# A change to a kernel

A Trainium2 kernel in raw Bass. Each change is traced through the code before it is run; then its result is given, and at the end why.

## The inputs

From the reference program:

~~~python
D_MODEL = 1024
BATCH = 1
SEQ = 1024
DEPTH = 1
GRID_W = 64
CTX_LEN = 256
D_MIX = D_MODEL
D_ATTN = D_MIX // 2
D_POOL = D_MIX - D_ATTN
MLA_HEADS = 4
QK_NOPE_DIM = 128
QK_ROPE_DIM = 64
QK_HEAD_DIM = QK_NOPE_DIM + QK_ROPE_DIM
V_HEAD_DIM = D_ATTN // MLA_HEADS
Q_LORA_RANK = 256
KV_LORA_RANK = 128
ROPE_AXIS_DIM = QK_ROPE_DIM // 2
ROPE_BASE = 10000.0
POOL_WINDOWS = (2, 4, 8, 16)
POOL_GROUPS = len(POOL_WINDOWS)
POOL_GROUP_DIM = D_POOL // POOL_GROUPS
Q_BLOCK = 128
NORM_EPS = 1e-6
OFF_CQ = 0
OFF_CKV = OFF_CQ + Q_LORA_RANK
OFF_KR = OFF_CKV + KV_LORA_RANK
OFF_GA = OFF_KR + QK_ROPE_DIM
OFF_PIN = OFF_GA + D_ATTN
OFF_GP = OFF_PIN + D_POOL
D_IN_PROJ = OFF_GP + D_POOL
DEPTH_2 = 2
N_EVEN = (DEPTH_2 + 1) // 2
N_ODD = DEPTH_2 // 2
CHUNK = 64
EPS = 1e-6
RET_HEADS = 4
RET_DV = D_MODEL // 2 // RET_HEADS
RET_DK = RET_DV
GLA_HEADS = 4
GLA_DV = D_MODEL // 2 // GLA_HEADS
GLA_DK = GLA_DV // 2
GLA_RANK = 16
GLA_TAU = 16.0
AB_IN = sum(AB_SIZES)
HGRN_DK = 128
def setup_inputs(seed=0):
    out = dict(first_inputs(seed))
    for name, value in second_inputs(seed + 1).items():
        if name != "x":
            out[name + "_2"] = value
    return out
def setup_inputs(seed=0):
    import zlib
    import numpy as np
    out = dict(_drawn_inputs(seed))
    spreads = {}
    factors = {'ctx': 6.634,
     'c_ctx': 3.5,
     'b_mod': 3.04,
     'q_lora_g': 8.0,
     'kv_lora_g': 6.098,
     'q_norm_g': 8.0,
     'k_norm_g': 8.0,
     'pool_scale': 2.733,
     'norm_mix_g_2': 2.807,
     'norm_ffn_g_2': 7.829,
     'final_norm_g_2': 8.098,
     'gla_b_a2_2': 3.723,
     'ret_norm_g_2': 21.721,
     'gla_norm_g_2': 8.0,
     'hgrn_lb_logits_2': 7.348,
     'hgrn_norm_g_2': 24.822}
    for name, (base, spread) in spreads.items():
        noise = np.random.default_rng([zlib.crc32(name.encode()), seed]).standard_normal(out[name].shape)
        drawn = base * np.exp(spread * noise) if base else spread * noise
        out[name] = __import__('jax').numpy.asarray(drawn.astype(out[name].dtype))
    for name, factor in factors.items():
        out[name] = (out[name] * factor).astype(out[name].dtype)
    return out
~~~

## The kernel

This version passes the check below. Parts that the changes do not touch are left out, as marked.

~~~python
import math
from contextlib import ExitStack, contextmanager
import numpy as np
import concourse.bass as bass
from concourse import mybir
P = 128
F32 = mybir.dt.float32
I32 = mybir.dt.int32
U32 = mybir.dt.uint32
ALU = mybir.AluOpType
ACT = mybir.ActivationFunctionType
AX = mybir.AxisListType
ds = bass.ds
D = 1024
T = 1024
# ... lines 16 to 18 left out
KD = D // P
# ... lines 20 to 28 left out
FF_T = D_FF // P
# ... lines 30 to 77 left out
    def at(self, off, *shape):
        n = math.prod(shape)
        ap = self.t[:, off:off + n]
        if len(shape) == 2:
            return ap.rearrange("p (a b) -> p a b", a=shape[0])
        if len(shape) == 3:
            return ap.rearrange("p (a b c) -> p a b c", a=shape[0], b=shape[1])
        return ap
# ... lines 86 to 224 left out
def front_stage(nc, g, I):
    A = g.arena
# ... lines 227 to 245 left out
    W = T + PAD
    pt, s2, s4, inv = A.at(12288, 4, W), A.at(43584, W), A.at(44624, W), A.at(45664, T)
# ... lines 248 to 263 left out
        before = [min(FILL, n + n // 2) for n in (i, i + 1)]
# ... lines 265 to 269 left out
    with stage(nc, "front", *names) as (block, cvec, rest, x0, x1, x2, x3, x4, x5, x6, x7, x8, x9, m0, m1, m2, m3, m4, m5, m6, m7, m_gate, w_l, w_ga, w_gp, w_pin,
# ... lines 271 to 273 left out
        x_in, m_in, br_out = (x0, x1, x2, x3, x4, x5, x6, x7, x8, x9), (m0, m1, m2, m3, m4, m5, m6, m7), (br0, br1)
# ... lines 275 to 690 left out
def attention_stage(nc, g, I):
    A = g.arena
# ... lines 693 to 698 left out
    ht = A.at(16384, KD, T)
# ... lines 700 to 713 left out
    with stage(nc, "attn", *names) as (block, w_in, x_in, sc, halved, neg, exped, tr_done, ev_done, pv, o_done, bt_tr, bt_taken, co_done, co_taken, xadded, root, xs_made, n_tr, n_taken, n_st, ht_in):
# ... lines 715 to 857 left out
        def _(dve):
# ... lines 859 to 887 left out
            def residual(t, n):
                dve.wait_ge(co_done, 2 * t + n + 1)
                half, own = slice(n * 512, (n + 1) * 512), g.br[:, t, n * 512:(n + 1) * 512]
# ... lines 891 to 1014 left out
def ffn_stage(nc, g, I, xt):
    A = g.arena
# ... lines 1017 to 1020 left out
    h, tmp, ht = A.at(24576, FF_T, T), A.at(47104, 4, 512), A.at(16384, KD, T)
    s1, s2, s4 = A.at(2048, 4, 512), A.at(0, 4, 512), A.at(4096, 4, 512)
    a11, a12, a21, a22 = xt[:, 0:4, 0:512], xt[:, 4:8, 0:512], xt[:, 0:4, 512:T], xt[:, 4:8, 512:T]
    s3 = a21
    t1, t2, t4 = (A.at(6144 + 512 * i, 4, P) for i in range(3))
    p1, u2, u3, g0 = (A.at(47104 + 512 * i, 512) for i in range(4))
    u1, g1 = p1, u3
# ... lines 1028 to 1031 left out
    K = FF_T // 2
    down_rows = w_down.rearrange("(k p) n -> p k n", p=P)
    PIECES = ((0, 4), (4, 8), (8, K))
    low = [A.at(10240, 4, 512), A.at(14336, 4, 512), A.at(8192, K - 8, 512)]
    high, spare = A.at(16384, K, 512), A.at(12288, 4, 512)
# ... lines 1037 to 1068 left out
    with stage(nc, "ffn", *names) as (block, w0, w1, mm, silu, hidden, s_made, t_made, pm, p1_made, g0_silu, g1_silu, taken, hid, x_low, x_high, b11, b21, b22, b12, b21_again, piece, piece_used, combined, summed, dn_done, xadded, root, xs_made, n_tr, n_taken):
# ... lines 1070 to 1225 left out
        def _(dve):
# ... lines 1227 to 1299 left out
            def add_piece(i, q, to):
                k0, k1 = PIECES[q]
                dve.wait_ge(piece, 16 * (3 * i + q + 1))
                own = low[q] if to is low else to[:, k0:k1, :]
# ... lines 1304 to 1395 left out
def mixer_zero_stage(nc, g, I):
    A = g.arena
    w = I["ab_w_in_2"].rearrange("a k n -> (a k) n")
    w_ab = I["ab_w_out_2"].rearrange("a k n -> (a k) n")
    F, H, L, HALF = 2, HEADS, NLEV - 1, P // 2
    S = L + 2
# ... lines 1402 to 1404 left out
    ht = g.ht
# ... lines 1406 to 1461 left out
    with stage(nc, "m0", *names) as (block, consts, pos_in, w0, w1, wg0, wg1, wo0, wo1, mm, v_taken, ba_taken, b_taken, zed, ln_made, la_made,
# ... lines 1463 to 1467 left out
        w_in, wg_in, wo_in, z_in = (w0, w1), (wg0, wg1), (wo0, wo1), (z_in0, z_in1)
        v_out, b_out, la_out, q_out, t_out, k_out = (vout0, vout1), (bout0, bout1), (laout0, laout1), (qout0, qout1), (tout0, tout1), (kout0, kout1, kout2)
        @block.sync
        def _(sp):
# ... lines 1472 to 1515 left out
            for s in range(24):
# ... lines 1517 to 1522 left out
                if 8 <= s < 16:
                    sp.wait_ge(rotated, s + 1)
                    sp.dma_start(z[s - 8][:, KK:KK + 512], r[s % 3]).then_inc(k_out[s % 3], 16)
                if 2 <= s < 10:
                    sp.wait_ge(tr_taken, s - 1)
                    sp.dma_start(z[s - 2][:, QT:QT + 512], qts[s % 2]).then_inc(q_out[s % 2], 16)
# ... lines 1529 to 1531 left out
                if s >= 16:
                    sp.wait_ge(v_taken, s - 8 + 1)
                    sp.dma_start(z[s - 16][:, BV:BV + 512], vs[s % 2]).then_inc(v_out[s % 2], 16)
# ... lines 1535 to 1551 left out
        def _(pe):
            def group(p, K, lhsT, rhs, rows_out=P, done=1):
                if p < 6:
                    pass
                elif p < 14:
                    pe.wait_ge(v_taken, p - 5)
# ... lines 1558 to 1565 left out
                else:
                    pe.wait_ge(v_taken, 8 + p - 43)
# ... lines 1568 to 1698 left out
            for s in range(24):
                if s % 8 == 0:
                    pe.wait_ge(w_in[s // 8 % 2], 16 * (s // 16 + 1))
# ... lines 1702 to 1704 left out
            pe.wait_ge(v_taken, 16)
# ... lines 1706 to 1751 left out
        def _(dve):
# ... lines 1753 to 1780 left out
            def logarithms(i):
                dve.wait_ge(ln_made, i + 1)
                V.scalar_tensor_tensor(ya[i % 2], ya[i % 2], 0.0, ua[i % 2], ALU.min, ALU.subtract).then_inc(la_made, 1)
# ... lines 1784 to 1793 left out
            for s in range(16):
# ... lines 1795 to 1798 left out
                V.tensor_tensor(m2.rearrange("p (a f) -> p a f", f=64), x4, g.axial[:, 1, s % 8, :].unsqueeze(1).broadcast_to([P, 8, 64]), ALU.mult).then_inc(rot_taken, 1)
                if s >= 3:
                    dve.wait_ge(turned, s - 2)
                if s >= 11:
                    dve.wait_ge(k_out[s % 3], 16 * key_stores(s - 3))
# ... lines 1804 to 1812 left out
            def differences(c, m):
# ... lines 1814 to 1818 left out
                V.tensor_tensor(right, halves(G[c % 2], s)[1], mid(c, s), ALU.subtract).then_inc(diff, 1)
# ... lines 1820 to 1846 left out
            def decays(c):
                dve.wait_ge(z_in[c % 2], 16 * (c // 2 + 1))
                for f in range(F):
                    last = V.tensor_tensor_scan(G[c % 2][:, f, :], g.ones, part(c, LA, F, P)[:, f, :], 0.0, ALU.mult, ALU.add)
                last.then_inc(g_made, 1)
                dve.drain()
                if c:
                    dve.wait_ge(trk, c)
                V.tensor_tensor(ek, G[c % 2][:, :, P - 1:P].broadcast_to([P, F, P]), G[c % 2], ALU.subtract).then_inc(ekd, 1)
# ... lines 1856 to 1858 left out
            def state_queries(c):
                dve.wait_ge(e1, c + 1)
                V.tensor_tensor(eq[c % 2], eq[c % 2], part(c, BQ, F, P), ALU.mult).then_inc(eq_made, 1)
            def update(c):
# ... lines 1863 to 1872 left out
                for f in range(F):
                    for u in range(2):
                        half, own = slice(64 * u, 64 * u + 64), slice(u * P, (u + 1) * P)
# ... lines 1876 to 1902 left out
            def take_x(t):
                dve.wait_ge(n1t, t + 1)
                V.tensor_tensor(ht[:, :, t * P:(t + 1) * P], g.ps[:, x_bank(t):x_bank(t) + 2, :].rearrange("p a (k t) -> p (a k) t", t=P), g.ffn_g[:, 0:8].unsqueeze(2).broadcast_to([P, KD, P]), ALU.mult).then_inc(ht_taken, 1)
# ... lines 1906 to 1912 left out
            for b in range(2):
                dve.wait_ge(v_out[b], 16 * 8)
                dve.wait_ge(t_out[b], 16 * 4)
            for c in range(NT + 2):
# ... lines 1917 to 1944 left out
                if c + 1 < NT:
                    decays(c + 1)
# ... lines 1947 to 1960 left out
                if c + 1 < NT:
                    state_queries(c + 1)
# ... lines 1963 to 1966 left out
        def _(act):
            def take_value(i):
                p = i if i < 8 else BVAL + i - 8
                act.wait_ge(mm, p + 1)
                if i >= 2:
                    act.wait_ge(v_out[i % 2], 16 * (i // 2))
                nc.scalar.activation(vs[i % 2], g.ps[:, p % 6, :], ACT.Copy).then_inc(v_taken, 1)
            def take_turned(s):
                act.wait_ge(turned, s + 1)
                if s < 8:
                    if s >= 2:
                        act.wait_ge(q_out[s % 2], 16 * (s // 2))
                    nc.scalar.activation(qts[s % 2], g.ps[:, 6 + s % 2, :], ACT.Copy).then_inc(tr_taken, 1)
                else:
                    if s >= 10:
                        act.wait_ge(t_out[s % 2], 16 * ((s - 8) // 2))
                    for h in range(H):
                        last = nc.scalar.activation(kts[s % 2][:, h * P:(h + 1) * P], g.ps[:, 6 + s % 2, h * P:(h + 1) * P], ACT.Copy, scale=1.0 / CHUNK_DECAY[h])
                    last.then_inc(tr_taken, 1)
            for i in range(8):
                take_value(i)
            for h in range(2):
                act.wait_ge(mm, BA + h + 1)
                nc.scalar.activation(bat[0:16, h * 512:(h + 1) * 512], g.ps[0:16, (BA + h) % 6, :], ACT.Copy).then_inc(ba_taken, 1)
            for i in range(8):
# ... lines 1992 to 1994 left out
                nc.scalar.activation(bqs[i % 2], g.ps[:, (BQK + i) % 6, :], ACT.Copy, scale=64 ** -0.5 if i < 4 else 1.0).then_inc(b_taken, 1)
                if i == 1:
                    act.wait_ge(angles, 1)
                    nc.scalar.activation(g.axial[:, 0, :, :], rc, ACT.Sin)
                    nc.scalar.activation(g.axial[:, 1, :, :], ang, ACT.Sin).then_inc(tables, 1)
# ... lines 2000 to 2008 left out
            for s in range(16):
                take_turned(s)
                if s >= 14:
                    take_value(8 + s - 14)
# ... lines 2013 to 2016 left out
            def chunk_exps(c):
                act.wait_ge(g_made, c + 1)
                if c >= 2:
                    act.wait_ge(o_done, c - 1)
                    act.wait_ge(picked, 10 * (c - 1))
                nc.scalar.activation(eg[c % 2], G[c % 2][:, :, P - 1], ACT.Exp, scale=1.0 / 16)
                nc.scalar.activation(eq[c % 2], G[c % 2], ACT.Exp, scale=1.0 / 16).then_inc(e1, 1)
                act.wait_ge(ekd, c + 1)
                nc.scalar.activation(ek, ek, ACT.Exp, scale=1.0 / 16).then_inc(ek_exp, 1)
# ... lines 2026 to 2034 left out
            for i in range(10, 16):
                take_value(i)
                if i == 12:
                    chunk_exps(0)
                if i == 13:
                    exps(0, 1)
            for b in range(3):
                act.wait_ge(k_out[b], 16 * key_stores(13 + (b + 2) % 3))
            for b in range(2):
                act.wait_ge(q_out[b], 16 * 4)
                act.wait_ge(t_out[b], 16 * 4)
            for c in range(NT + 2):
# ... lines 2047 to 2057 left out
                if now:
# ... lines 2059 to 2062 left out
                    nc.scalar.activation(kd, g.ps[:, 2 * (turn_of(c, 3) % 2), 0:256].rearrange("p (f n) -> p f n", n=P), ACT.Copy).then_inc(kd_made, 1)
                    exps(c, 3)
                if before:
# ... lines 2066 to 2068 left out
                    nc.scalar.activation(ot[:, 0:4, :], g.ps[:, 4, :].rearrange("p (f n) -> p f n", n=P), ACT.Copy, scale=norm_r)
                    nc.scalar.activation(ot[:, 4:8, :], g.ps[:, 5, :].rearrange("p (f n) -> p f n", n=P), ACT.Copy, scale=norm_g).then_inc(ot_ready, 1)
# ... lines 2071 to 2078 left out
                if c + 1 < NT:
                    chunk_exps(c + 1)
# ... lines 2081 to 2085 left out
def layer_zero(nc, g, I):
    A = g.arena
# ... lines 2088 to 2093 left out
    ffn_stage(nc, g, I, g.ht)
# ... lines 2095 to 2126 left out
def mixer_one_stage(nc, g, I):
    A = g.arena
    w = I["c_w_in_2"].rearrange("a k n -> (a k) n")
    w_c = I["c_w_out_2"].rearrange("a k n -> (a k) n")
    F, H, L, HALF = KD, KD, NLEV - 1, P // 2
    S = L + 2
    ht, wb = A.at(16384, KD, T), [A.at(8192, KD, 512), A.at(12288, KD, 512)]
# ... lines 2134 to 2148 stand in the diff
    G, Gk, eq, kc = ([A.at(26624 + 2048 * i + 1024 * b, F, P) for b in range(2)] for i in range(4))
    ek, kd = A.at(34816, F, P), A.at(35840, F, P)
    state = [A.at(36864, F, P), g.axial.rearrange("p a t r -> p (a t r)").rearrange("p (f n) -> p f n", f=F)]
    st = A.at(37888, H, P)
    kl = [A.at(38912 + 1024 * b, F, P) for b in range(2)]
# ... lines 2154 to 2177 left out
    def gate_of(n):
        return wb[0][:, :, n % 4 * P:(n % 4 + 1) * P]
    def rise_of(n):
        return wb[1][:, :, n % 4 * P:(n % 4 + 1) * P]
    def feature(m):
# ... lines 2183 to 2200 stand in the diff
            sp.dma_start(mask[:, 0:P + L * HALF], I["half_mask"]).then_inc(const_in, 16)
            sp.dma_start(norm_col, I["hgrn_norm_g_2"].rearrange("a (p n) -> (a p) n", n=1)).then_inc(const_in, 16)
            sp.dma_start(wr, I["moe_router_2"].rearrange("a (k p) e -> p (a k) e", p=P)).then_inc(const_in, 16)
            for c in range(NT):
                sp.dma_start(g.ht_dram[c].rearrange("p k t -> p k t"), ht[:, :, c * P:(c + 1) * P]).then_inc(ht_out, 16)
            sp.wait_ge(x_out, 16 * NT)
            for n in range(2):
                sp.dma_start(wv[n], blocks_of(w, 2 * D, 512)(n)).then_inc(w_in[n], 16)
            def next_columns(n):
                sp.wait_ge(pm, 7 * (n + 1))
                for b in range(2):
                    sp.dma_start(wb[b][:, :, n * P:(n + 1) * P], blocks_of(w, 512 * b + n * P, P)(0)).then_inc(w_q[n], 16)
            def store_keys(m):
                sp.wait_ge(f_taken, m + 1)
                sp.dma_start(g.lk_dram.rearrange(by_chunk)[:, :, feature(m), :], lko.rearrange("p (c t) -> p c t", t=P)).then_inc(k_out, 16)
            def store_decays(m):
                sp.wait_ge(lf_made, m + 1)
                sp.dma_start(g.lf_dram.rearrange(by_chunk)[:, :, feature(m), :], lfo.rearrange("p (c t) -> p c t", t=P)).then_inc(f_out, 16)
# ... lines 2219 to 2228 left out
            for i in range(F):
                if i == 6:
                    sp.wait_ge(pm, 7 * GROUPS)
                    sp.wait_ge(f_out, 16 * F)
                    sp.wait_ge(k_out, 16 * F)
                    sp.dma_start(lf, g.lf_dram[0].rearrange("p f t -> p (f t)")).then_inc(lf_in, 16)
                    sp.dma_start(lk, g.lk_dram[0]).then_inc(lk_in, 16)
                sp.wait_ge(q_taken, i + 1)
                sp.dma_start(g.q_dram.rearrange(by_chunk)[:, :, feature(i), :], both[i // 2 % 2][i % 2].rearrange("p (c t) -> p c t", t=P)).then_inc(q_out[i // 2 % 2], 16)
            for n in range(2):
                sp.dma_start(wg[n], blocks_of(w, 3 * D, 512)(n)).then_inc(wg_in[n], 16)
# ... lines 2240 to 2260 stand in the diff
                    sp.wait_ge(kc_made, c + 1)
                    sp.dma_start(lf, g.lf_dram[c + 1].rearrange("p f t -> p (f t)")).then_inc(lf_in, 16)
                    sp.dma_start(lk, g.lk_dram[c + 1]).then_inc(lk_in, 16)
                t = c - 2
                if t >= 0:
                    sp.wait_ge(xadded, 2 * t + 2)
                    sp.dma_start(g.x_dram[t * P:(t + 1) * P, :], x[t % 2]).then_inc(x_stored[t % 2], 16)
                    sp.wait_ge(xs_made, t + 1)
                    sp.dma_start(g.h_dram[t * P:(t + 1) * P, :], xs).then_inc(xs_st, 16)
                    if c < NT:
                        sp.wait_ge(n3t, t + 1)
                        sp.wait_ge(x_stored[t % 2], 16 * (t // 2 + 1))
                        sp.dma_start(x[c % 2], g.x_dram[c * P:(c + 1) * P, :]).then_inc(x_in[c % 2], 16)
                if c + 2 < NT:
# ... lines 2275 to 2277 left out
                    sp.dma_start(q[c % 2], g.q_dram[c + 2]).then_inc(q_in[c % 2], 16)
                    sp.dma_start(v[c % 2], g.v_dram[(c + 2) * P:(c + 3) * P, :]).then_inc(v_in[c % 2], 16)
# ... lines 2280 to 2283 left out
        def _(pe):
            def scores(c, i):
# ... lines 2286 to 2288 left out
                if i < 2:
                    pe.wait_ge(kc_made, c + 1)
                    pe.wait_ge(q_in[c % 2], 16 * (c // 2 + 1))
# ... lines 2292 to 2306 left out
            def keys_values(c):
                pe.wait_ge(kd_made, c + 1)
                pe.wait_ge(v_in[c % 2], 16 * (c // 2 + 1))
# ... lines 2310 to 2360 left out
            def out(c):
# ... lines 2362 to 2364 left out
                elif c == 1:
# ... lines 2366 to 2381 left out
            for n in range(GROUPS):
                gate, rise = gate_of(n), rise_of(n)
                if n >= 4:
                    pe.wait_ge(w_q[n - 4], 32)
                if n >= 2:
                    pe.wait_ge(taken, 6 * (n - 2) + 4)
                product(n, 0, a11, gate[:, 0:4, :])
                if n >= 2:
                    pe.wait_ge(taken, 6 * (n - 1))
                product(n, 2, a12, gate[:, 4:8, :])
                pe.wait_ge(t_made, 2 * n + 1)
                product(n, 1, s2, t2)
                pe.wait_ge(s_made, 1)
                product(n, 3, s3, rise[:, 0:4, :])
                pe.wait_ge(p1_made, n + 1)
                product(n, 0, s1, t1)
                pe.wait_ge(taken, 6 * n + 2)
                pe.wait_ge(t_made, 2 * n + 2)
# ... lines 2400 to 2417 stand in the diff
                    scores(c, 0)
                    scores(c, 1)
                    gates(c, 0)
                    turn_keys(c)
                    scores(c, 2)
# ... lines 2423 to 2462 left out
        def _(dve):
# ... lines 2464 to 2467 left out
            def differences(c, m):
# ... lines 2469 to 2473 left out
                V.tensor_tensor(er[lev % 2].rearrange("p f (b s) -> p f b s", s=s), halves(G[c % 2], s)[1], mid(G[c % 2], c, s), ALU.subtract).then_inc(diff, 1)
            def queries(c, m):
                lev, s = level(c, m), LEVELS[m - 1]
                dve.wait_ge(ex, lev + 1)
                if m == 1:
                    dve.wait_ge(q_in[c % 2], 16 * (c // 2 + 1))
# ... lines 2480 to 2493 left out
            def decays(c):
                dve.wait_ge(lf_in, 16 * (c + 1))
                for f in range(F):
                    last = V.tensor_tensor_scan(G[c % 2][:, f, :], g.ones, lf[:, f * P:(f + 1) * P], 0.0, ALU.mult, ALU.add)
                last.then_inc(g_made, 1)
                dve.drain()
                dve.wait_ge(lk_in, 16 * (c + 1))
                V.tensor_tensor(Gk[c % 2], lk, G[c % 2], ALU.subtract).then_inc(gk_made, 1)
                dve.drain()
            def last_decays(c):
                if c:
                    dve.wait_ge(trk, c)
                V.tensor_tensor(ek, Gk[c % 2], G[c % 2][:, :, P - 1:P].broadcast_to([P, F, P]), ALU.add).then_inc(ekd, 1)
            def state_queries(c):
                dve.wait_ge(e1, c + 1)
                dve.wait_ge(q_in[c % 2], 16 * (c // 2 + 1))
                V.tensor_tensor(eq[c % 2], eq[c % 2], q[c % 2], ALU.mult).then_inc(eq_made, 1)
# ... lines 2511 to 2521 left out
            def normed(t):
# ... lines 2523 to 2525 left out
                for a in range(2):
                    half = slice(a * 512, (a + 1) * 512)
# ... lines 2528 to 2534 left out
            def residual(t, n):
                dve.wait_ge(co_done, 2 * t + n + 1)
                dve.wait_ge(x_in[t % 2], 16 * (t // 2 + 1))
# ... lines 2538 to 2552 left out
            def weights_a(n):
# ... lines 2554 to 2557 left out
                else:
                    dve.wait_ge(w_q[n - 4], 32)
                V.tensor_tensor(t1, rise[:, 0:4, :], gate[:, 0:4, :], ALU.subtract)
                dve.drain()
                V.tensor_tensor(t2, rise[:, 4:8, :], t1, ALU.subtract)
                V.tensor_tensor(rise[:, 0:4, :], rise[:, 4:8, :], rise[:, 0:4, :], ALU.subtract).then_inc(t_made, 1)
# ... lines 2564 to 2569 stand in the diff
            weights_a(0)
            V.tensor_tensor(s3, a11, a21, ALU.subtract)
            V.tensor_tensor(s4, a12, s2, ALU.subtract).then_inc(s_made, 1)
            weights_b(0)
            V.tensor_tensor(la, g.lb[:, 0:8], g.lb[:, 8:16], ALU.subtract).then_inc(bound, 1)
# ... lines 2575 to 2578 left out
            V.tensor_tensor(g.ln_1lb, la, lm, ALU.subtract)
            dve.drain()
            V.tensor_tensor(cdiff, g.ln_1lb, g.ln_lb, ALU.subtract).then_inc(bounds, 1)
            dve.wait_ge(const_in, 48)
            V.tensor_tensor(wr, wr, g.ffn_g[:, 8:16].unsqueeze(2).broadcast_to([P, KD, NE]), ALU.mult).then_inc(wr_made, 1)
            def forget_a(m):
                f, pre = feature(m), both[m // 2 % 2][m % 2]
                dve.wait_ge(ln1, m + 1)
                V.scalar_tensor_tensor(y0, pre, 0.0, u1, ALU.min, ALU.subtract).then_inc(y_made, 1)
                dve.drain()
                if m:
                    dve.wait_ge(k_out, 16 * m)
                V.scalar_tensor_tensor(lko, y0, g.ln_1lb[:, f:f + 1], pre, ALU.add, ALU.subtract).then_inc(f_taken, 1)
            def forget_b(m):
                f = feature(m)
                if m:
                    dve.wait_ge(f_out, 16 * m)
                V.tensor_scalar(lfo, y0, g.ln_1lb[:, f:f + 1], g.ln_lb[:, f:f + 1], ALU.add, ALU.max)
                dve.drain()
                dve.wait_ge(ln2, m + 1)
                V.tensor_tensor(lfo, lfo, u2, ALU.add).then_inc(lf_made, 1)
            for n in range(GROUPS):
                one, two = both[n % 2]
                low, high = slice(0, 512), slice(512, T)
# ... lines 2603 to 2605 left out
                if n >= 6:
                    dve.wait_ge(q_out[n % 2], 32)
                dve.wait_ge(p1_made, n + 1)
                dve.wait_ge(pm, 7 * n + 2)
                V.tensor_tensor(one[:, low], p1, bank(2), ALU.add).then_inc(taken, 1)
                dve.wait_ge(pm, 7 * n + 3)
                V.tensor_tensor(two[:, low], p1, bank(1), ALU.add).then_inc(taken, 1)
                dve.drain()
                dve.wait_ge(pm, 7 * n + 4)
                V.tensor_tensor(one[:, high], two[:, low], bank(3), ALU.add).then_inc(taken, 1)
# ... lines 2616 to 2622 left out
                V.tensor_tensor(two[:, high], one[:, high], bank(0), ALU.add)
                V.tensor_tensor(two[:, low], two[:, low], bank(0), ALU.add).then_inc(taken, 1)
                if n + 1 < GROUPS:
                    weights_a(n + 1)
                dve.drain()
                dve.wait_ge(pm, 7 * n + 6)
# ... lines 2629 to 2634 stand in the diff
                    forget_b(2 * n - 2)
                    dve.drain()
                    forget_a(2 * n - 1)
# ... lines 2638 to 2666 stand in the diff
                if now:
                    queries(c, 1)
                if last_but:
                    residual(c - 2, 1)
                if now:
# ... lines 2672 to 2693 left out
                if c + 1 < NT:
                    decays(c + 1)
# ... lines 2696 to 2699 left out
                if c + 1 < NT:
                    last_decays(c + 1)
# ... lines 2702 to 2712 left out
                if c + 1 < NT:
                    state_queries(c + 1)
# ... lines 2715 to 2718 left out
        def _(act):
# ... lines 2720 to 2725 left out
            def chunk_exps(c):
                act.wait_ge(g_made, c + 1)
                if c >= 2:
                    act.wait_ge(o_done, c - 1)
                    act.wait_ge(updated, c - 1)
                nc.scalar.activation(eg[c % 2], G[c % 2][:, :, P - 1], ACT.Exp)
                nc.scalar.activation(eq[c % 2], G[c % 2], ACT.Exp).then_inc(e1, 1)
                act.wait_ge(lk_in, 16 * (c + 1))
                nc.scalar.activation(kc[c % 2], lk, ACT.Exp).then_inc(kc_made, 1)
            def key_exps(c):
                act.wait_ge(ekd, c + 1)
                nc.scalar.activation(ek, ek, ACT.Exp).then_inc(ek_made, 1)
# ... lines 2738 to 2754 left out
            def take_x(t, half=None):
                if half is None:
                    act.wait_ge(n3t, t + 1)
                    nc.scalar.activation(ht3, g.ps[:, x_bank(t):x_bank(t) + 2, :].rearrange("p a (f n) -> p (a f) n", n=P), ACT.Copy).then_inc(ht3_ready, 1)
                else:
                    act.wait_ge(n3t, t + half + 1)
                    act.wait_ge(lg_done, t)
                    nc.scalar.activation(ht3[:, 4 * half:4 * half + 4, :], g.ps[:, x_bank(t) + half, :].rearrange("p (f n) -> p f n", n=P), ACT.Copy).then_inc(ht3_ready, 1)
# ... lines 2763 to 2769 left out
            def take_first(n):
                act.wait_ge(pm, 7 * n + 1)
                if n:
                    act.wait_ge(taken, 6 * (n - 1) + 2)
                nc.scalar.activation(p1, g.ps[:, 4 * (n % 2), :], ACT.Copy).then_inc(p1_made, 1)
            def forgets(m):
                if m < F:
                    act.wait_ge(taken, 6 * (m // 2) + 5 + m % 2)
                    if m:
                        act.wait_ge(y_made, m)
                    nc.scalar.activation(u1, both[m // 2 % 2][m % 2], ACT.Abs)
                if m:
# ... lines 2782 to 2784 left out
                    nc.scalar.activation(u2, y0, ACT.Abs, bias=cdiff[:, feature(m - 1):feature(m - 1) + 1])
                act.drain()
                if m < F:
                    nc.scalar.activation(u1, u1, ACT.Exp, scale=-1.0)
                if m:
                    nc.scalar.activation(u2, u2, ACT.Exp, scale=-1.0)
                act.drain()
                if m:
                    nc.scalar.activation(u2, u2, ACT.Ln, bias=1.0).then_inc(ln2, 1)
                if m < F:
                    nc.scalar.activation(u1, u1, ACT.Ln, bias=1.0).then_inc(ln1, 1)
            def queries_of(n):
                for a in range(2):
                    act.wait_ge(taken, 6 * n + 5 + a)
                    q_pre = both[n % 2][a]
                    nc.scalar.activation(q_pre, q_pre, ACT.Silu).then_inc(q_taken, 1)
            for n in range(GROUPS):
                take_first(n)
                if 1 <= n <= 4:
                    forgets(2 * n - 2)
                    forgets(2 * n - 1)
                if n == 4:
                    forgets(F)
# ... lines 2808 to 2815 stand in the diff
                if c == NT:
                    squares_x(c - 2)
                    act.drain()
                    root_x()
# ... lines 2820 to 2830 left out
                if now:
# ... lines 2832 to 2835 left out
                    nc.scalar.activation(kd, g.ps[:, 2:4, :].rearrange("p a (f n) -> p (a f) n", n=P), ACT.Copy).then_inc(kd_made, 1)
                    exps(c, 3)
                if before:
# ... lines 2839 to 2841 left out
                    nc.scalar.activation(ot, g.ps[:, 4:6, :].rearrange("p a (f n) -> p (a f) n", n=P), ACT.Copy, scale=norm_col).then_inc(ot_ready, 1)
# ... lines 2843 to 2859 left out
                if c + 1 < NT:
                    chunk_exps(c + 1)
                if now:
                    exps(c, 6)
                if c + 1 < NT:
                    key_exps(c + 1)
# ... lines 2866 to 2869 left out
def layer_one_mixer(nc, g, I):
    A = g.arena
    g.x, g.ht = A.at(0, NT, D), A.at(16384, KD, T)
# ... lines 2873 to 2876 left out
def router(nc, g, S, sems):
    iotas, consts, steps, tokens, topped, exped, weighed, counted, cols_made, ids, tabled, listed = sems
# ... lines 2879 to 2893 left out
    def on_gpsimd(pool):
        nc.gpsimd.iota(iota8, [[1, NE]], base=0, channel_multiplier=0, allow_small_or_imprecise_dtypes=True)
        pool.drain().then_inc(iotas, 1)
        nc.gpsimd.tensor_tensor(exclusive, g.tri, g.ones, ALU.subtract)
# ... lines 2898 to 2924 left out
    def on_vector(dve):
# ... lines 2926 to 2933 left out
        v.tensor_tensor(w12[:, :, 0], g.top[:, :, 1], g.top[:, :, 0], ALU.subtract).then_inc(exped, 1)
# ... lines 2935 to 2939 left out
        step(v.tensor_scalar(cc[:, NE:Q], cnt, float(UNIT), 0.0, ALU.subtract, ALU.max))
# ... lines 2941 to 2947 left out
        step(v.tensor_tensor(base, rank, second, ALU.subtract))
        step(v.tensor_reduce(place, ahead, AX.X, ALU.add))
        step(v.tensor_tensor(more, place[:, NE:Q], place[:, 0:NE], ALU.subtract))
# ... lines 2951 to 2960 left out
        step(v.tensor_scalar(block, block, MAGIC, None, ALU.subtract))
# ... lines 2962 to 2980 left out
def expert_stage(nc, g, I, A, x, grow, out):
# ... lines 2982 to 2992 left out
    ring, late, res, junk = [A.at(46080, D), A.at(46080 + D, D), g.gate_row, g.axial.rearrange("p a t r -> p (a t r)")], A.at(0, NT, D), A.at(16384, NT, D), A.at(24576, D)
# ... lines 2994 to 3000 left out
    sems = (*ROUTE, "xg0", "xg1", "xg2", "xg3", "u0", "u1", "d0", "d1", "xt_tr", "xt", "up", "sg", "hid", "dn", "yt", "yt_tr", "yg", "yout", "zero",
            "places", "begin", "x_home", "ye0", "ye1", "ye2", "ye3", "added", "all_out", *(f"late{t}" for t in range(NT)), "sum", "root", "ready", "out")
    with stage(nc, "moe", *sems) as (block, *handles):
        route, (xg0, xg1, xg2, xg3, u0, u1, d0, d1, x_turned, xt_ready, up_done, silu, hidden, dn_done, yt_ready, y_turned, yg_ready, y_out, zeroed, places, begin, x_home, ye0, ye1, ye2, ye3, added, all_out, l0, l1, l2, l3, l4, l5, l6, l7, summed, root, ready, stored) = handles[:len(ROUTE)], handles[len(ROUTE):]
# ... lines 3005 to 3041 left out
        def _(pool):
            def gather(b, list_of):
                nc.gpsimd.indirect_dma_start(xg[:, b, :], None, g.h_dram, bass.IndirectOffsetOnAxis(ap=list_of[:, b:b + 1], axis=0),
                                             bounds_check=T - 1, oob_is_err=False).then_inc(xgot[b], 16)
# ... lines 3046 to 3062 left out
            pool.dma_start(x, g.x_dram.rearrange("(t p) d -> p t d", p=P)).then_inc(x_home, 16)
# ... lines 3064 to 3158 left out
        def _(act):
# ... lines 3160 to 3164 left out
            with act.Fori(0, n) as u:
# ... lines 3166 to 3173 left out
                for k in range(NB_DN):
                    act.wait_ge(dn_done, u * NB_DN + (k + 3))
                    nc.scalar.activation(yt[:, k, :], g.ps[:, 4 + k % 2, :], ACT.Copy).then_inc(yt_ready, 1)
# ... lines 3177 to 3182 left out
            nc.scalar.activation(g.mark[:, 2:3], g.ones[:, 0:1], ACT.Copy).then_inc(all_out, 1)
# ... lines 3184 to 3264 left out
    A = g.arena
# ... lines 3266 to 3270 left out
    A = g.arena
# ... lines 3272 to 3275 left out
    g.x, g.ht = A.at(0, NT, D), A.at(16384, KD, T)
# ... lines 3277 to 3284 left out
def program(nc, I, out):
    with ExitStack() as cx:
# ... lines 3287 to 3289 left out
        arena = sb("arena", 49600)
        g.arena = Arena(arena)
        psum = cx.enter_context(nc.psum_tensor("psum", [P, 8, 512], F32))
        g.ps = psum
# ... lines 3294 to 3304 left out
        g.axial = sb("axial", 2, NT, ROPE)[:, :, :, :]
# ... lines 3306 to 3324 left out
        g.x_dram = nc.dram_tensor("x_dram", (T, D), F32).ap()
        g.ht_dram, g.lf_dram, g.lk_dram, g.q_dram = (nc.dram_tensor(f"{n}_dram", (NT, P, KD, P), F32).ap() for n in ("ht", "lf", "lk", "q"))
        g.v_dram = nc.dram_tensor("v_dram", (T, D), F32).ap()
# ... lines 3328 to 3339 left out
    arrays, I = {}, {}
# ... lines 3341 to 3343 left out
        I[name] = nc.dram_tensor(f"in_{name}", a.shape, mybir.dt.from_np(a.dtype), kind="ExternalInput").ap()
# ... lines 3345 to 3347 left out
~~~

## The check

Each version is built for the chip and then run in the instruction-level simulator with its race detector on. The run must end, and the outputs must be finite and agree with the reference within bounds. A version can fail by a data race, a semaphore race, a deadlock, NaN or inf, wrong values, a read of memory that it has not written, or a refusal by the build. The simulator fills memory that was never written with NaN and refuses most reads of bytes that still belong to an earlier tile.

## Change 1, to the kernel above

~~~diff
--- before.py
+++ after.py
@@ -2134,15 +2134,17 @@
     wv = [A.at(0, KD, 512), A.at(4096, KD, 512)]
     wg, wc = wb, wv
     GROUPS = F
-    s1, s2, s3, s4 = (A.at(40960 + 2048 * i, 4, 512) for i in range(4))
+    s1, s2, s3, s4 = (A.at(35840 + 2048 * i, 4, 512) for i in range(4))
     a11, a12, a21, a22 = ht[:, 0:4, 0:512], ht[:, 4:8, 0:512], ht[:, 0:4, 512:T], ht[:, 4:8, 512:T]
     both = [[A.at(24576 + 2048 * b + 1024 * a, T) for a in range(2)] for b in range(2)]
     p1 = A.at(28672, 512)
     t1, t2, t4 = (A.at(29184 + 512 * i, 4, P) for i in range(3))
-    u1, y0, u2, lfo, lko = (A.at(35840 + 1024 * i, T) for i in range(5))
-    vo = [A.at(31744, 512), A.at(32256, 512), A.at(33792, 512), A.at(34304, 512)]
-    q = [A.at(40960 + 1024 * b, F, P) for b in range(2)]
-    v = [A.at(43008 + 1024 * b, D) for b in range(2)]
+    u1, y0, u2, lfo, lko = (A.at(44032 + 1024 * i, T) for i in range(5))
+    vt1, vt2, vt4 = (A.at(o, 4, 256) for o in (29696, 31744, 33792))
+    vacc = [[A.at(o + 512 * i, 512) for i in range(2)] for o in (25600, 27648)]
+    vp1 = [g.axial.rearrange("p a t r -> p (a t r)")[:, 256 * b:256 * b + 256] for b in range(2)]
+    q = [A.at(44032 - 3072 * b, F, P) for b in range(2)]
+    v = [A.at(41984 + 1024 * b, D) for b in range(2)]
     hc = [A.at(45056 + 1024 * b, KD, P) for b in range(2)]
     lf, lk = A.at(47104, D), A.at(48128, F, P)
     x = [A.at(24576 + 1024 * b, D) for b in range(2)]
@@ -2183,18 +2185,22 @@
         return m // 2 + 4 * (m % 2)
     def logit_bank(t):
         return 4 if t < NT - 2 else 0
+    def nth(p, j):
+        return 2 * p + j if p < 2 and j < 2 else 5 * p + j + 2 if p < 2 else 7 * p + j
+    def nth_taken(p, j):
+        return nth(p, j) + 1 - (p + 1 if j < 2 else max(p + 1, 2))
     names = ("const_in", "ht_out", "wg0", "wg1", "w0", "w1", "wc0", "wc1", "wq0", "wq1", "wq2", "wq3", "s_made", "t_made", "pm", "p1_made", "taken", "mm", "bound", "bounds", "ln1", "y_made", "f_taken", "ln2", "lf_made",
-             "k_out", "f_out", "q_taken", "qout0", "qout1", "v_taken", "vout0", "vout1", "vout2", "vout3",
+             "k_out", "f_out", "q_taken", "qout0", "qout1", "vfirsts", "vtaken", "v_made", "vt_made", "vout0", "vout1",
              "lf_in", "lk_in", "q_in0", "q_in1", "v_in0", "v_in1", "h_in0", "h_in1", "x_in0", "x_in1", "zeroed",
              "g_made", "gk_made", "e1", "kc_made", "ekd", "ek_made", "eq_made", "sc", "picked", "diff", "ex", "ql_made", "trk", "kd_made", "kdv", "updated",
              "o_done", "squared", "root", "og_made", "ot_tr", "ot_ready", "gg_done", "gate_made", "co_done", "xadded", "root3", "xs_made", "n3t", "ht3_ready", "lg_done", "lg_taken", "x_st0", "x_st1", "xs_st", "wr_made")
     with stage(nc, "m1", *names) as (block, const_in, ht_out, wg0, wg1, w0, w1, wc0, wc1, wq0, wq1, wq2, wq3, s_made, t_made, pm, p1_made, taken, mm, bound, bounds, ln1, y_made, f_taken, ln2, lf_made,
-                                     k_out, f_out, q_taken, qout0, qout1, v_taken, vout0, vout1, vout2, vout3,
+                                     k_out, f_out, q_taken, qout0, qout1, vfirsts, vtaken, v_made, vt_made, vout0, vout1,
                                      lf_in, lk_in, q_in0, q_in1, v_in0, v_in1, h_in0, h_in1, x_in0, x_in1, zeroed,
                                      g_made, gk_made, e1, kc_made, ekd, ek_made, eq_made, sc, picked, diff, ex, ql_made, trk, kd_made, kdv, updated,
                                      o_done, squared, root, og_made, ot_tr, ot_ready, gg_done, gate_made, co_done, xadded, root3, xs_made, n3t, ht3_ready, lg_done, lg_taken, x_st0, x_st1, xs_st, wr_made):
         wg_in, w_in, wc_in = (wg0, wg1), (w0, w1), (wc0, wc1)
-        q_out, v_out, w_q = (qout0, qout1), (vout0, vout1, vout2, vout3), (wq0, wq1, wq2, wq3)
+        q_out, v_out, w_q = (qout0, qout1), (vout0, vout1), (wq0, wq1, wq2, wq3)
         q_in, v_in, h_in, x_in, x_stored = (q_in0, q_in1), (v_in0, v_in1), (h_in0, h_in1), (x_in0, x_in1), (x_st0, x_st1)
         @block.sync
         def _(sp):
@@ -2240,21 +2246,23 @@
             for b in range(2):
                 sp.wait_ge(q_out[b], 16 * 4)
             sp.wait_ge(ht_out, 16 * NT)
+            sp.dma_start(q[0], g.q_dram[0]).then_inc(q_in[0], 16)
+            sp.dma_start(x[0], g.x_dram[0:P, :]).then_inc(x_in[0], 16)
             for c in range(2):
-                sp.dma_start(q[c], g.q_dram[c]).then_inc(q_in[c], 16)
                 sp.dma_start(hc[c], g.ht_dram[c]).then_inc(h_in[c], 16)
-                sp.dma_start(x[c], g.x_dram[c * P:(c + 1) * P, :]).then_inc(x_in[c], 16)
             for n in range(2):
-                for j in range(8):
-                    i = 8 * n + j
-                    sp.wait_ge(v_taken, i + 1)
-                    sp.dma_start(g.v_dram[j * P:(j + 1) * P, n * 512:(n + 1) * 512], vo[i % 4]).then_inc(v_out[i % 4], 16)
-                sp.wait_ge(mm, 8 * (n + 1))
+                for t in range(4):
+                    for i in (1, 0):
+                        sp.wait_ge(v_made, 8 * n + 2 * t + 2 - i)
+                        sp.dma_start(g.v_dram[(t + 4 * i) * P:(t + 4 * i + 1) * P, n * 512:(n + 1) * 512], vacc[t % 2][i]).then_inc(v_out[t % 2], 16)
+                sp.wait_ge(mm, 28 * (n + 1))
                 sp.dma_start(wc[n], blocks_of(w_c, 0, 512)(n)).then_inc(wc_in[n], 16)
-            for b in range(4):
-                sp.wait_ge(v_out[b], 16 * 4)
-            for c in range(2):
-                sp.dma_start(v[c], g.v_dram[c * P:(c + 1) * P, :]).then_inc(v_in[c], 16)
+            for b in range(2):
+                sp.wait_ge(v_out[b], 16 * 8)
+            sp.dma_start(v[0], g.v_dram[0:P, :]).then_inc(v_in[0], 16)
+            sp.dma_start(q[1], g.q_dram[1]).then_inc(q_in[1], 16)
+            sp.dma_start(v[1], g.v_dram[P:2 * P, :]).then_inc(v_in[1], 16)
+            sp.dma_start(x[1], g.x_dram[P:2 * P, :]).then_inc(x_in[1], 16)
             for c in range(NT + 2):
                 if c + 1 < NT:
                     sp.wait_ge(gk_made, c + 1)
@@ -2400,18 +2408,43 @@
                 product(n, 1, a22, t4)
                 pe.wait_ge(taken, 6 * n + 1)
                 product(n, 2, s4, rise[:, 4:8, :])
+            def value_product(n, t, j, stationary, moving):
+                i = 28 * n + nth(t, j)
+                if i < 4:
+                    pe.wait_ge(taken, 6 * (GROUPS - 1))
+                elif i < 8:
+                    pe.wait_ge(taken, 6 * GROUPS)
+                else:
+                    m, q = divmod(i - 8, 28)
+                    u, k = [(u, k) for u in range(4) for k in range(7) if nth(u, k) == q][0]
+                    if k == 0:
+                        pe.wait_ge(vfirsts, 4 * m + u + 1)
+                    else:
+                        pe.wait_ge(vtaken, 24 * m + nth_taken(u, k))
+                for k in range(4):
+                    last = nc.tensor.matmul(g.ps[:, i % 8, 0:256], stationary[:, k, :], moving[:, k, :], start=(k == 0), stop=(k == 3))
+                last.then_inc(mm, 1)
+            def first_two(n, t):
+                value_product(n, t, 0, ht[:, 0:4, t * P:(t + 1) * P], wv[n][:, 0:4, 0:256])
+                value_product(n, t, 1, ht[:, 4:8, t * P:(t + 1) * P], wv[n][:, 4:8, 0:256])
+            def other_five(n, t):
+                own, far = slice(t * P, (t + 1) * P), slice((t + 4) * P, (t + 5) * P)
+                pe.wait_ge(vt_made, 2 * n + 1)
+                value_product(n, t, 2, s2[:, :, own], vt2)
+                value_product(n, t, 3, s3[:, :, own], wv[n][:, 0:4, 256:512])
+                value_product(n, t, 4, s1[:, :, own], vt1)
+                pe.wait_ge(vt_made, 2 * n + 2)
+                value_product(n, t, 5, ht[:, 4:8, far], vt4)
+                value_product(n, t, 6, s4[:, :, own], wv[n][:, 4:8, 256:512])
             for n in range(2):
                 pe.wait_ge(w_in[n], 16)
-                for j in range(8):
-                    i = 8 * n + j
-                    if i < 8:
-                        pe.wait_ge(taken, 6 * (GROUPS - 1) if j < 4 else 6 * GROUPS)
-                    else:
-                        pe.wait_ge(v_taken, i - 7)
-                    for k in range(KD):
-                        last = nc.tensor.matmul(g.ps[:, j, :], ht[:, k, j * P:(j + 1) * P], wv[n][:, k, :], start=(k == 0), stop=(k == KD - 1))
-                    last.then_inc(mm, 1)
-            pe.wait_ge(v_taken, 16)
+                first_two(n, 0)
+                first_two(n, 1)
+                for t in range(4):
+                    if t >= 2:
+                        first_two(n, t)
+                    other_five(n, t)
+            pe.wait_ge(vtaken, 48)
             for c in range(NT + 2):
                 now, before, last_but = c < NT, 1 <= c <= NT, c >= 2
                 if now:
@@ -2564,6 +2597,15 @@
             def weights_b(n):
                 dve.drain()
                 V.tensor_tensor(t4, gate_of(n)[:, 4:8, :], t2, ALU.subtract).then_inc(t_made, 1)
+            def value_weights(n):
+                wt = wv[n]
+                dve.wait_ge(w_in[n], 16)
+                V.tensor_tensor(vt1, wt[:, 0:4, 256:512], wt[:, 0:4, 0:256], ALU.subtract)
+                dve.drain()
+                V.tensor_tensor(vt2, wt[:, 4:8, 256:512], vt1, ALU.subtract)
+                V.tensor_tensor(wt[:, 0:4, 256:512], wt[:, 4:8, 256:512], wt[:, 0:4, 256:512], ALU.subtract).then_inc(vt_made, 1)
+                dve.drain()
+                V.tensor_tensor(vt4, wt[:, 4:8, 0:256], vt2, ALU.subtract).then_inc(vt_made, 1)
             V.tensor_tensor(s1, a21, a22, ALU.add)
             dve.drain()
             V.tensor_tensor(s2, s1, a11, ALU.subtract)
@@ -2629,6 +2671,9 @@
                 V.tensor_tensor(one[:, high], one[:, high], bank(1), ALU.add).then_inc(taken, 1)
                 if n + 1 < GROUPS:
                     weights_b(n + 1)
+                else:
+                    value_weights(0)
+                    dve.drain()
                 dve.wait_ge(pm, 7 * n + 7)
                 V.tensor_tensor(two[:, low], two[:, low], bank(2), ALU.add).then_inc(taken, 1)
                 if 1 <= n <= 4:
@@ -2638,29 +2683,54 @@
                 if n == 4:
                     dve.drain()
                     forget_b(F - 1)
-            def take_value(i):
+            def value_at(n, t, j):
+                i = 28 * n + nth(t, j)
                 dve.wait_ge(mm, i + 1)
-                if i >= 4:
-                    dve.wait_ge(v_out[i % 4], 16 * (i // 4))
-                V.tensor_copy(vo[i % 4], g.ps[:, i % 8, :]).then_inc(v_taken, 1)
-            for i in range(3):
-                take_value(i)
-            for b in range(2):
-                dve.wait_ge(q_out[b], 16 * 4)
-            decays(0)
-            last_decays(0)
-            for i in range(3, 6):
-                take_value(i)
-            state_queries(0)
-            for i in range(6, 16):
-                take_value(i)
+                return g.ps[:, i % 8, 0:256]
+            def value_second(n, t):
+                low, high = vacc[t % 2]
+                if n or t >= 2:
+                    dve.wait_ge(v_out[t % 2], 32 * (2 * n + t // 2))
+                else:
+                    dve.wait_ge(q_out[t], 16 * 4)
+                dve.drain()
+                dve.wait_ge(vfirsts, 4 * n + t + 1)
+                V.tensor_tensor(low[:, 0:256], vp1[t % 2], value_at(n, t, 1), ALU.add).then_inc(vtaken, 1)
+            def value_others(n, t):
+                low, high = vacc[t % 2]
+                V.tensor_tensor(low[:, 256:512], vp1[t % 2], value_at(n, t, 2), ALU.add).then_inc(vtaken, 1)
+                dve.drain()
+                V.tensor_tensor(high[:, 0:256], low[:, 256:512], value_at(n, t, 3), ALU.add).then_inc(vtaken, 1)
+                dve.drain()
+                P5 = value_at(n, t, 4)
+                V.tensor_tensor(high[:, 256:512], high[:, 0:256], P5, ALU.add)
+                V.tensor_tensor(low[:, 256:512], low[:, 256:512], P5, ALU.add).then_inc(vtaken, 1)
+                dve.drain()
+                V.tensor_tensor(high[:, 0:256], high[:, 0:256], value_at(n, t, 5), ALU.add).then_inc(vtaken, 1)
+                dve.drain().then_inc(v_made, 1)
+                if n == 0 and t == 3:
+                    value_weights(1)
+                dve.drain()
+                V.tensor_tensor(low[:, 256:512], low[:, 256:512], value_at(n, t, 6), ALU.add).then_inc(vtaken, 1)
+                dve.drain().then_inc(v_made, 1)
+            for n in range(2):
+                value_second(n, 0)
+                value_second(n, 1)
+                for t in range(4):
+                    if t >= 2:
+                        value_second(n, t)
+                    value_others(n, t)
+                    if n == 0 and t == 0:
+                        decays(0)
+                        last_decays(0)
+                    if n == 1 and t == 1:
+                        state_queries(0)
             dve.wait_ge(k_out, 16 * F)
             dve.wait_ge(f_out, 16 * F)
             V.memset(st, 0.0)
             V.memset(kl[0], 0.0)
             V.memset(kl[1], 0.0)
             dve.drain()
-            dve.wait_ge(mm, 16)
             differences(0, 1)
             for c in range(NT + 2):
                 now, before, last_but = c < NT, 1 <= c <= NT, c >= 2
@@ -2808,8 +2878,19 @@
                 if n >= 5:
                     queries_of(n - 1)
             queries_of(GROUPS - 1)
-            chunk_exps(0)
-            key_exps(0)
+            def take_value_first(n, t):
+                act.wait_ge(mm, 28 * n + nth(t, 0) + 1)
+                if t >= 2:
+                    act.wait_ge(vtaken, 24 * n + nth_taken(t - 2, 2))
+                elif n:
+                    act.wait_ge(vtaken, 24 * (n - 1) + nth_taken(t + 2, 2))
+                nc.scalar.activation(vp1[t % 2], g.ps[:, (28 * n + nth(t, 0)) % 8, 0:256], ACT.Copy).then_inc(vfirsts, 1)
+            for n in range(2):
+                for t in range(4):
+                    take_value_first(n, t)
+                    if n == 1 and t == 1:
+                        chunk_exps(0)
+                        key_exps(0)
             exps(0, 1)
             for c in range(NT + 2):
                 now, before, last_but = c < NT, 1 <= c <= NT, c >= 2
~~~

### Trace

1. The hunks in order.
   - Layout: `s1..s4` move to 35840..44032 and `u1, y0, u2, lfo, lko` to 44032..49152. `vo` goes. `vt1/vt2/vt4` sit at 29696, 31744, 33792 (1024 each), `vacc` at 25600..26624 and 27648..28672, `vp1` in `g.axial` 0..512. `q` is at 44032 and 40960, `v` at 41984 and 43008.
   - Names: `nth`, `nth_taken`; `v_taken` and four `vout` become `vfirsts, vtaken, v_made, vt_made` and two `vout`.
   - sync: early loads of `q[0], x[0], hc`; value stores by `v_made`; late loads of `v, q[1], x[1]`.
   - PE: 56 products of 256 columns, banks `i % 8`.
   - DVE: `value_weights`, `value_second`, `value_others`; `wait_ge(mm, 16)` removed.
   - ACT: `take_value_first`; `chunk_exps(0)` and `key_exps(0)` move inside it.

2. Is the algebra right? With B11, B21 the left columns and B12, B22 the right, `vt1`=B12-B11, `vt2`=B22-vt1, the in-place T3=B22-B12, `vt4`=B21-vt2. Products 0..6 are A11·B11, A12·B21, S2·T2, S3·T3, S1·T1, A22·T4, S4·B22. DVE forms low left = P0+P1; low right = P0+P2, then +P4, +P6; high left = P0+P2+P3, then +P5; high right = P0+P2+P3+P4. With S1=A21+A22, S2=S1-A11, S3=A11-A21, S4=A12-S2 these are the four correct blocks, and T4's reversed sign turns the usual subtraction into the add used. `far` is tokens (t+4)·P, and the store row `(t + 4 * i) * P` agrees.

3. Does `nth` follow PE order? `first_two(0)` is 0,1; `first_two(1)` is 2,3; `other_five(0)` is 4..8 by `5 * p + j + 2`; `other_five(1)` is 9..13; t=2 is 14..20; t=3 is 21..27. This matches. `nth_taken`: (0,1) gives 1, (1,1) gives 2, (0,2) gives 4+1-2=3, (2,1) gives 15+1-3=13, (3,6) gives 28-4=24. DVE increments 1+1+5+5, then 6 and 6, in that order. The P4 pair increments once, after its second read, so the bank is not freed early.

4. Bank reuse. Products 0..3 wait `taken` 42, so group 6 has left banks 0..3; 4..7 wait 48 for group 7. Product 8 (0,6) reuses bank 0 from (0,0), and waits `vfirsts` 1. Product 28 waits on q=20, (2,6): `vtaken` 18, right. Product 55 waits on i=47, n=1, q=19, (2,5): 24+17=41; DVE's count after (1,2,5) is 24+12+5=41. At the end `pe.wait_ge(vtaken, 48)` covers DVE reads, and DVE waited `vfirsts` for each ACT read. All reads are ordered.

5. `vp1[t % 2]` reuse. ACT t=2 waits `nth_taken(0,2)`=3, which is the last read of `vp1[0]` for t=0. For n=1, t=0 the wait is `nth_taken(2,2)`=14, the read of (0,2,2). DVE waits `vfirsts` 4n+t+1 before both reads. Axial's second printed role is `state[1]`, used only in the chunk loop. Its first write is left out; no printed line touches axial earlier in the stage.

6. `vt` buffers. `vt1` 29696..30720 is the old `t2`, `t4`. `value_weights(0)` runs after `dve.wait_ge(pm, 7 * n + 6)` with n=7; product six is the last reader of `t4` and product three of `t2`. T1 and T3 write order: `vt1` is drained before `wt` right-top is overwritten. PE's first two products read only columns 0:256, which DVE never writes. PE waits `vt_made` 2n+1 for `vt1`, `vt2` and T3, and 2n+2 for `vt4`. Could `value_weights(1)` overwrite tables in use? It follows `value_at(0, 3, 5)`, and matmuls complete in program order (the Trainium skill's TensorE page), so T1, T2 and T4 have been read; product 6 reads `wv[0]`, not a table.

7. `vacc` against its neighbours. `vacc[0]` is `both[0][1]`, and `value_second(0,0)` waits `q_out[0]` 64; `vacc[1]` is `both[1][1]`, guarded by `q_out[1]` 64. On later trips (0,2) waits 32, (1,0) 64, (1,3) 96. Each is two stores per t, and the next stores on that semaphore need a `v_made` produced after this wait, so the count is exact and not shared with a later DMA. `decays(0)` writes `G[0]` 26624..27648 after both `q_out` waits and `Gk[0]` 28672..29696 (old `p1`, `t1`, finished), and `last_decays(0)` writes `ek` 34816..35840, which touches neither `vt4` nor `s1`. `decays(1)` writes `G[1]`, which is `vacc[1]`; its `lf_in` 32 comes from a load issued after sync waited `v_out` 128 on both.

8. `s1..s4` must live to product 55. Early loads go to `q[0]` 44032..45056, `hc` 45056..47104, `x[0]` 24576..25600: none enters 35840..44032. Their old tenants `u1`, `y0`, `u2` are finished by `f_out` and `k_out` of 16·F, waited at `i == 6`; that same wait precedes `lf` over `lfo` and `lk` over `lko`. Loads of `q[1]`, `v` come after `v_out` 128, hence after mm 56. Memsets of `st` and `kl` overlap `s2`, `s3`, but DVE has seen mm 56 in `value_at(1, 3, 6)`; the removed mm wait is covered by it too. `eq[0]` 30720..31744 and `kc[0]` 32768..33792 interleave with the `vt` tables without overlap. `eg` and the mask stand in left-out lines; the ranges held during the first phase have the same union as before (35840..49152, 31744..32768, 33792..34816), so an early tenant such as the mask gains no new neighbour. Where `eg` sits, written while `s` is live, is not printed.

9. Read-after-write on DVE. In `value_others` every reuse of low right or high left has a `dve.drain()` in between. Both stores wait on `dve.drain().then_inc(v_made, 1)`: sync waits 8n+2t+1 for `high` and +2 for `low`, and both halves are complete at those points, low left having come from `value_second`.

10. Cycles. `w_in[0]` is loaded before the group loop's column loads, so `value_weights(0)` is fed. ACT reaches the firsts after `queries_of(7)`, which needs `taken` 48 only. DVE's `decays(0)` needs `lf_in`, `lk_in`, issued at `i == 6`. ACT stands in `chunk_exps(0)` after first (1,1); `g_made` and `ekd` came in n=0, and DVE's `state_queries(0)` then needs only `e1`, `q_in[0]`. Sync's `mm` 28 before n=1's stores depends on no n=1 store. `wc[0]` overwrites `wv[0]` after mm 28, with DVE's work on it earlier. No cycle appears.

11. Operands: each new tensor op has at most one PSUM input, outputs are fp32 in SBUF, matmuls are 256 columns in one bank, and both `k` halves run `start` to `stop`. The semaphore list grows by one, to about ninety.

12. No fault was found. The riskiest access is `value_weights(1)` overwriting `vt1`, closed by the wait in `value_at(0, 3, 5)`; next is `decays(1)` over `vacc[1]`, closed by `lf_in` 32 behind `v_out` 128. Residual doubt rests on unseen placements (`eg`). The forecast is a pass.

Verdict before the run: it passes the check (chance of passing: 85 in 100).

### Result

The version passed the check. It also gave the right result on a Trainium2 chip.

## Why change 1 passed

A near version failed with a data race:

~~~text
RaceCondition: Single-core race (core 0)
WRITE(arena) without proper synchronization with prior op READ(arena) that updates m1_qout0 to 64, but this WRITE only waited on m1_qout0 >= 32 since its last clear or decrement (104 increments before that are not counted). The prior op is SDMA packets on HWDGE queue of SP (qSPDynamicHW) engines 0,1,2,3,4,5,6,7,8,9,10,11,12,13,14,15 (#290 on engine 0).
[cut]
~~~

From that version to this one:

~~~diff
--- before.py
+++ after.py
@@ -2692,7 +2692,6 @@
                 if n or t >= 2:
                     dve.wait_ge(v_out[t % 2], 32 * (2 * n + t // 2))
-                elif t == 1:
-                    for b in range(2):
-                        dve.wait_ge(q_out[b], 16 * 4)
+                else:
+                    dve.wait_ge(q_out[t], 16 * 4)
                 dve.drain()
                 dve.wait_ge(vfirsts, 4 * n + t + 1)
~~~

The easiest place to break is the first write of `vacc[0]`. `low` in `value_second(0, 0)` starts at 25600. That is also `both[0][1]`, whose last contents are still being stored to `g.q_dram`.

Stores `i` = 0, 1, 4, 5 use `q_out[0]`. The last, `i` = 5, reads `both[0][1]` and brings the count to 64. Before this point DVE has waited only for 32, through `dve.wait_ge(q_out[n % 2], 32)`. The passing line `dve.wait_ge(q_out[t], 16 * 4)` at t = 0 requires the full 64. At t = 1 it does the same for `vacc[1]`, which is `both[1][1]`, and both waits precede `decays(0)`.

The near version made these waits only at `elif t == 1`, so its t = 0 write had none. Its message says this: a write to the arena against a read that takes `m1_qout0` to 64, with only >= 32 waited. The message names no instruction for the write, so its being the `low[:, 0:256]` add of `value_second(0, 0)` is likely. The deciding rule comes from the message, and the Trainium skill's DMA page agrees: of the counts on a DMA's own semaphore, only the full one shows that the DMA has finished. In the kernel before the change, DVE rewrote the buffers of `both`, once their last stores were issued, only after the `q_out` waits that stand before `decays(0)`.

The trace in hindsight. The forecast was right. Step 7 decided it: "`value_second(0,0)` waits `q_out[0]` 64", the very wait that the near version lacked. Step 12 ranked `value_weights(1)` and `decays(1)` as riskier, but step 7 had already closed the real place.

One number is false. Step 11 says the semaphore list grows by one "to about ninety"; the printed names come to 83. The growth by one is right: `v_taken`, `vout2` and `vout3` go, and `vfirsts`, `vtaken`, `v_made` and `vt_made` come.

Steps 5 and 8 left the first write of `state[1]` and the place of `eg` open, as their lines are left out. The pass, in the simulator and on the chip, shows no failure from them in these runs.

To carry over. When a change places a new accumulator over a buffer that a DMA is still storing, check that the wait for that store's full count stands before the first write of each slot, including slot 0, and not only before the later one.
